# A change to a kernel

A Trainium2 kernel in raw Bass. Each change is traced through the code before it is run; then its result is given, and at the end why.

## The inputs

From the reference program:

~~~python
D_MODEL = 2048
BATCH = 1
SEQ = 128
DEPTH = 1
DEC_BATCH = 1
DEC_SEQ = 256
PAST_LEN = 128
GRID_W = 64
MIX_W = D_MODEL
ML_HEADS = 4
ML_W = MIX_W // 2
ML_DH = ML_W // ML_HEADS
SSM_W = MIX_W - ML_W
SSM_P = 64
SSM_HEADS = SSM_W // SSM_P
SSM_N = 128
SSM_G = 2
SSM_R = SSM_HEADS // SSM_G
CONV_K = 5
CONV_CH = SSM_W + 2 * SSM_G * SSM_N
D_FF = 256 * ((8 * D_MODEL // 3 + 255) // 256)
CHUNK = 128
N_MOD = 9
EPS = 1e-6
COL_SIZES = (ML_W, ML_W, ML_W, ML_W, 2 * ML_HEADS, 2 * ML_HEADS, SSM_W, CONV_CH, 2 * SSM_HEADS)
COL_SPLITS = tuple(sum(COL_SIZES[:i + 1]) for i in range(len(COL_SIZES) - 1))
IN_W = sum(COL_SIZES)
kernel_name = "hybrid_mlstm_ssd_diffusion_step"
_drawn_inputs = setup_inputs
def setup_inputs(seed: int = 0) -> dict:
    key = jax.random.key(seed)
    ks = jax.random.split(key, 26)
    nrm = lambda k, shape, s: jax.random.normal(k, shape, jnp.float32) * s
    dt0 = jnp.exp(jax.random.uniform(ks[13], (DEPTH, 2, SSM_HEADS), jnp.float32, np.log(1e-3), np.log(1e-1)))
    gate_bias = nrm(ks[12], (DEPTH, 2, 2, ML_HEADS), 0.1)
    gate_bias = gate_bias.at[:, 1].add(jnp.linspace(3.0, 6.0, ML_HEADS, dtype=jnp.float32))
    return {
        'x_prompt': nrm(ks[0], (BATCH, SEQ, D_MODEL), 1.0),
        'x_sample': nrm(ks[1], (DEC_BATCH, DEC_SEQ, D_MODEL), 1.0),
        'state_mlstm_C': nrm(ks[2], (DEC_BATCH, DEPTH, 2, ML_HEADS, ML_DH, ML_DH), 0.5),
        'state_mlstm_n': nrm(ks[3], (DEC_BATCH, DEPTH, 2, ML_HEADS, ML_DH), 0.5),
        'state_mlstm_m': nrm(ks[4], (DEC_BATCH, DEPTH, 2, ML_HEADS), 1.0),
        'state_ssm': nrm(ks[5], (DEC_BATCH, DEPTH, 2, SSM_HEADS, SSM_P, SSM_N), 0.5),
        'c': nrm(ks[6], (DEC_BATCH, D_MODEL), 1.0),
        'c_ctx': nrm(ks[7], (D_MODEL,), 1.0),
        'w_ada': nrm(ks[8], (DEPTH, D_MODEL, N_MOD * D_MODEL), D_MODEL ** -0.5),
        'b_ada': nrm(ks[9], (DEPTH, N_MOD * D_MODEL), 0.02),
        'norm_g': 1.0 + nrm(ks[10], (DEPTH, 6, D_MODEL), 0.05),
        'w_in': nrm(ks[11], (DEPTH, D_MODEL, IN_W), D_MODEL ** -0.5),
        'gate_bias': gate_bias,
        'dt_bias': dt0 + jnp.log(-jnp.expm1(-dt0)),
        'a_log': jnp.log(jax.random.uniform(ks[14], (DEPTH, 2, SSM_HEADS), jnp.float32, 1.0, 16.0)),
        'd_skip': 1.0 + nrm(ks[15], (DEPTH, SSM_HEADS), 0.1),
        'conv_w': nrm(ks[16], (DEPTH, CONV_K, CONV_CH), CONV_K ** -0.5),
        'conv_b': nrm(ks[17], (DEPTH, CONV_CH), 0.02),
        'ml_norm_g': 1.0 + nrm(ks[18], (DEPTH, ML_W), 0.05),
        'ssm_norm_g': 1.0 + nrm(ks[19], (DEPTH, SSM_W), 0.05),
        'w_out': nrm(ks[20], (DEPTH, MIX_W, D_MODEL), MIX_W ** -0.5),
        'ffn_w_gate': nrm(ks[21], (DEPTH, 2, D_MODEL, D_FF), D_MODEL ** -0.5),
        'ffn_w_up': nrm(ks[22], (DEPTH, 2, D_MODEL, D_FF), D_MODEL ** -0.5),
        'ffn_w_down': nrm(ks[23], (DEPTH, 2, D_FF, D_MODEL), D_FF ** -0.5),
    }
def setup_inputs(seed=0):
    import zlib
    import numpy as np
    out = dict(_drawn_inputs(seed))
    spreads = {}
    factors = {}
    for name, (base, spread) in spreads.items():
        noise = np.random.default_rng([zlib.crc32(name.encode()), seed]).standard_normal(out[name].shape)
        drawn = base * np.exp(spread * noise) if base else spread * noise
        out[name] = __import__('jax').numpy.asarray(drawn.astype(out[name].dtype))
    for name, factor in factors.items():
        out[name] = (out[name] * factor).astype(out[name].dtype)
    return out
~~~

## The kernel

This version passes the check below. Parts that the changes do not touch are left out, as marked.

~~~python
from contextlib import ExitStack
import concourse.bass as bass
from concourse import mybir
ALU = mybir.AluOpType
ACT = mybir.ActivationFunctionType
F32 = mybir.dt.float32
F32R = mybir.dt.float32r
P = 128
D = 2048
KT = D // P
TOK_P, TOK_S = 128, 256
TOK = TOK_P + TOK_S
NCH = TOK // P
# ... lines 14 to 18 left out
SSM_W = D - ML_W
SSM_P = 64
SSM_H = SSM_W // SSM_P
SSM_N = 128
SSM_G = 2
# ... lines 24 to 34 left out
XBC_T = (SSM_W + 2 * SSM_G * SSM_N) // P
PK, PC = 4, 256
PW = PK * PC
NR, NS, AHEAD = 8, 4, 3
U = KT // PK
FFN_IT = D_FF // 512
# ... lines 41 to 58 stand in the diff
    main, ada = list(main), list(ada)
    assert body.count("m") == len(main) and body.count("a") == len(ada)
    return [(ada if kind == "a" else main).pop(0) for kind in body]
def ada_units(n, strips=None):
    return [("a" if strips is None or k < strips else "b", k, q) for k in range(n) for q in range(U)]
def ffn_pieces(n, part):
    if part == "tail":
        return [("d", 0, q) for q in range(DOWN)]
    main = [(kind, s, q) for kind, s in (("g", 0), ("d", 0), ("u", 0), ("g", 1), ("u", 1)) for q in range(DOWN if kind == "d" else U)]
# ... lines 68 to 74 stand in the diff
    if n == 0 and part == "loop":
# ... lines 76 to 98 stand in the diff
OUT_PARTS = (0, 2, 3, 1)
OUT_UNITS = [("A", t, OUT_PARTS[:3]) for t in range(4)] + [("F", 4, OUT_PARTS)] + [("B", t, OUT_PARTS[3:]) for t in range(4)]
OUT_UNITS += [("F", t, OUT_PARTS) for t in range(5, 8)]
MIX_UNITS += OUT_UNITS
SLOTS = [(kind, t, q, u, q == parts[0], q == parts[-1]) for u, (kind, t, parts) in enumerate(MIX_UNITS) for q in parts]
# ... lines 104 to 111 left out
FFN1, LOOP1, TAIL1, P_GATES, P_MIX, FFN2, EARLY2, LOOP2, TAIL2, TOTAL = [
    sum(len(x) for x in _PHASES[:n + 1]) for n in range(len(_PHASES))]
P_PART = [{"first": FFN1, "loop": LOOP1}, {"first": FFN2, "early": EARLY2, "loop": LOOP2}]
GATE_STEPS = [(P_GATES + j, *piece) for j, piece in enumerate(GATE_PIECES)]
KINDS = [k for part in _PHASES for k in part]
MAIN = [p for p, k in enumerate(KINDS) if k not in "ab"]
# ... lines 118 to 124 left out
N_HI = counts(lambda p: p in M_OF)
# ... lines 126 to 145 stand in the diff
TOK_UNITS = (0, 2, 3, 4, 5)
GATE_AT = {3: 0, 5: 1, 9: 2, 12: 3, 17: 4}
SSM_STEPS = [(g, c, d, n) for g in range(SSM_G) for n, (c, d) in enumerate(STEPS)]
PAIRS = ((0, 1), (2, 3), (5, 4))
# ... lines 150 to 215 left out
V_CONVW, V_BADA, V_CCTX, V_C = 128, 256, 400, 416
VEC_ROWS = ((124, 0), (60, 128), (128, 256), (16, 384), (32, V_CCTX))
N_VEC = 7
N_COLS = 11
def at(const, i, per):
    return const if i is None else i * per + const
def of_piece(table, p, i, per, each=1):
# ... lines 223 to 230 left out
    def link(self, ins):
        ins.then_inc(self.sem, 1)
        self.n += 1
        self.eng.wait_ge(self.sem, self.n)
def hybrid_step(nc, A):
    with ExitStack() as ctx:
        def sb(name, shape, dt=F32):
            return ctx.enter_context(nc.sbuf_tensor(name, shape, dt))
# ... lines 239 to 248 left out
        w_raw = sb("w_raw", [P, NR, PW])
        w_hi = sb("w_hi", [P, NS, PW], F32R)
        w_lo = sb("w_lo", [P, NS, PW], F32R)
        idn = sb("idn", [P, P])
        ones = sb("ones", [P, P])
        maskneg = sb("maskneg", [P, 2, P])
        vecT = sb("vecT", [P, 432])
        modT = sb("modT", [P, ADA_T, 2])
# ... lines 257 to 262 stand in the diff
        gcol = sb("gcol", [P, 16])
        dsk = sb("dsk", [P, SSM_H])
# ... lines 265 to 270 left out
        psum = [PS[:, b, :] for b in range(8)]
        def am(kb, n):
# ... lines 273 to 283 left out
        x_dia = am(17.5, TOK).rearrange("p (c t) -> p c t", c=NCH)
# ... lines 285 to 291 left out
        x_tok = y[:, :, :].rearrange("p k t -> p (k t)").rearrange("p (c n) -> p c n", c=NCH)
# ... lines 293 to 302 left out
        cols = am(15.125, 4 * NCH * P).rearrange("p (q c r) -> p q c r", q=4, c=NCH)
# ... lines 304 to 347 left out
        ada_clear, ada_row_ready = sem("ada_clear"), sem("ada_row_ready")
        ada_mac, ada_summed = sem("ada_mac"), sem("ada_summed")
        ada_cols, ada_done = sem("ada_cols"), sem("ada_done")
        const_ready, pool_step, dve_step = sem("const_ready"), sem("pool_step"), sem("dve_step")
        x_loaded, cond_loaded, vec_loaded, cols_loaded, gw_loaded = sem("x_loaded"), sem("cond_loaded"), sem("vec_loaded"), sem("cols_loaded"), sem("gw_loaded")
        vec_tr, vec_ready, c_ready = sem("vec_tr"), sem("vec_ready"), sem("c_ready")
        xt_tr, xT_ready = sem("xt_tr"), sem("xT_ready")
        x_ms, x_std, x_diag, x_spread, x_rows = sem("x_ms"), sem("x_std"), sem("x_diag"), sem("x_spread"), sem("x_rows")
# ... lines 356 to 359 left out
        y_zeroed, y_done, u_ready = sem("y_zeroed"), sem("y_done"), sem("u_ready")
# ... lines 361 to 384 left out
        def wait_pe(eng, p, i=None, per=0):
            eng.wait_ge(pe_piece, of_piece(N_PE, p, i, per))
        def wait_raw(eng, p, i=None, per=0):
            eng.wait_ge(raw_loaded[p % NR], at(16 * (p // NR + 1), i, 16 * per // NR))
# ... lines 389 to 397 left out
        w_ada = by_tile(A["w_ada"][0])
        w_gate = [by_tile(A["ffn_w_gate"][0, n]) for n in range(2)]
        w_up = [by_tile(A["ffn_w_up"][0, n]) for n in range(2)]
# ... lines 401 to 427 left out
        def ada_unit(n, part, k):
            return {"first": ADA_FIRST, "loop": UNIT_LOOP, "early": UNIT_LATE}[part] + k
        def summed(unit):
            return UNIT_SUMS <= unit < UNIT_MIX or unit >= UNIT_LATE
        def sums_before(unit):
            return unit - UNIT_SUMS - (ADA_MIX if unit >= UNIT_LATE else 0)
        ROOT_BANK = psum[5]
        def sum_bank(name):
# ... lines 436 to 443 stand in the diff
        def token_bank(cc, c):
            return (5, 0, 1)[c] if cc % 2 else 2 + c
        OUT_BLOCKS = [(c, cc) for c in range(NCH) for cc in range(4)]
        OUT_BANKS = (7, 6, 4, 3, 2)
# ... lines 448 to 451 left out
        def wait_evicted(eng, u):
            kind, t, _ = MIX_UNITS[u]
# ... lines 454 to 465 left out
        with nc.Block() as block:
            @block.sync
            def _(sp):
                def load(p, src, i=None, per=0, tiles=PK):
                    old = p - NR
                    if old >= 0 and KINDS[old] == "a":
                        wait_pe(sp, old, i, per)
                    elif old >= 0 and KINDS[old] == "b":
                        sp.wait_ge(ada_mac, of_piece(N_B, old, i, per, OPS_PIECE))
                    elif old >= 0:
                        wait_lo(sp, old, i, per)
                    dst = w_raw[:, p % NR, :].rearrange("p (k n) -> p k n", k=tiles)
# ... lines 478 to 483 stand in the diff
                def ffn_step(n, part, it0, i):
# ... lines 485 to 498 left out
                def ffn(n):
# ... lines 500 to 505 left out
                    for j in range(DOWN):
                        if n:
# ... lines 508 to 524 stand in the diff
                        load(p, block_of(w_in, COL_XBC + PC * XBC_ORDER[n], q))
# ... lines 526 to 542 left out
            def _(pe):
# ... lines 544 to 548 left out
                def unit_piece(p, q, b0, i=None, per=0, fresh=None):
                    wait_lo(pe, p, i, per)
                    if fresh is not None:
                        wait_lo_tiles(pe, fresh, PK * (q + 1))
                    for f in range(2):
                        for k in range(PK):
# ... lines 555 to 570 stand in the diff
                        pe.wait_ge(ada_clear, 2)
                    pe.wait_ge(ada_mac, at(OPS_UNIT * (sums_before(unit) + 1), i, OPS_UNIT * each))
                    pe.wait_ge(ada_done, at(unit, i, each))
                    for f in range(2):
                        for g in range(2):
                            r = 32 * (2 * f + g)
# ... lines 577 to 590 stand in the diff
                def square_sum(name, k):
                    base, count = SQ[name]
                    pe.wait_ge(sq_ready, base + k + 1)
                    if k == 0 and base:
                        pe.wait_ge(std_ready, SQ_ORDER.index(name))
                    pe.matmul(sum_bank(name)[:, 0:TOK], ones[:, :], sq[:, (base + k) % 2, :], start=(k == 0),
                              stop=(k == KT - 1)).then_inc(ss_mm, 1)
                def added_sum(name):
# ... lines 599 to 601 left out
                    if base:
                        pe.wait_ge(std_ready, SQ_ORDER.index(name))
# ... lines 604 to 610 stand in the diff
                    for r in blocks:
                        n, col = VEC_ROWS[r]
                        last = pe.transpose(psum[4][:, col:col + n], vec_rows[0:n, r, :], idn[0:n, 0:n])
                    last.then_inc(vec_tr, 1)
# ... lines 615 to 648 stand in the diff
                        cc, half = divmod(j, 2)
                        wait_lo(pe, p, i, 0 if i is None else len(ffn_pieces(n, part)))
                        if j == 0:
                            pe.wait_ge(hid_lo_ready, at(4 * (FFN_IT * n + it + 1), i, 4))
# ... lines 653 to 666 left out
                    def down_piece(p, j, it, i=None, part=None):
# ... lines 668 to 675 left out
                        for f in range(2):
                            bank = (4 if j % 2 else 2) + f
                            for k in range(PK):
                                last = product(psum[bank][:, 0:TOK], slot(p), k * PC + f * P, hid_hi[:, k, :],
                                               hid_lo[:, k, :], k == 0, k == PK - 1)
                        last.then_inc(pe_piece, 1)
# ... lines 682 to 702 stand in the diff
                                pe.wait_ge(silu_ready, at(read, i, 4))
                            if kind == "u" and q == 0 and (s or first) and read:
                                pe.wait_ge(hid_ready, at(read, i, 4))
                            if n and q == 0 and not first and (kind, s) in (("u", 0), ("g", 1)):
                                pe.wait_ge(y_done, at(Y3_BASE + Y3_STEP * (it0 - 1) + (Y3_STEP if s else 3 * NCH), i, Y3_STEP))
                            elif kind == "u" and q == 0 and not first and n == 0:
                                pe.wait_ge(y_done, at(tiles_before + KT * (it0 - 1) + (KT if s else KT - 2), i, KT))
                            if kind == "d":
                                down_piece(p, q, it0 - 1, i, part)
# ... lines 712 to 720 stand in the diff
                    for part, it0, times in FFN_PARTS[n]:
# ... lines 722 to 726 left out
                    for j in range(DOWN):
                        down_piece(tail_of(n) + j, j, FFN_IT - 1)
                        if n == 0 and j == 0:
# ... lines 730 to 739 stand in the diff
# ... lines 740 to 743 left out
                        for c in range(NCH):
                            last = pe.transpose(psum[4 + f][:, P * c:P * c + P], src[:, P * c:P * c + P], idn[:, :])
                        last.then_inc(conv_tr, 1)
# ... lines 747 to 752 stand in the diff
                        continue
# ... lines 754 to 758 left out
                    if pending is not None:
                        ada_columns(pending)
                        pending = None
                    if q == U - 1 and n - 1 in TOK_UNITS:
                        conv_transposes(n - 1)
                def mix_piece(j):
                    kind, t, q, u, first, last = SLOTS[j]
# ... lines 766 to 962 left out
            def _(act):
# ... lines 964 to 967 left out
                def make_hi(p, i=None, per=0):
                    wait_raw(act, p, i, per)
                    if M_OF[p] >= NS:
                        wait_pe(act, MAIN[M_OF[p] - NS], i, per)
                    act.activation(w_hi[:, slot(p), :], w_raw[:, p % NR, :], ACT.Copy).then_inc(w_hi_ready, 1)
# ... lines 973 to 1063 left out
                def first_tiles(pair):
                    hi_of(0, (2 * pair, 2 * pair + 1))
                for t in range(KT):
                    act.wait_ge(xt_tr, t + 1)
                    act.activation(xT[:, t, :], psum[2 + t % 2][:, 0:TOK], ACT.Copy).then_inc(xT_ready, 1)
# ... lines 1069 to 1082 stand in the diff
                    square("x1", k, xT[:, k, :])
# ... lines 1084 to 1140 left out
                def load_rows(n):
                    g, c, d, step = SSM_STEPS[n]
                    r = ROW_SS[d] + 8 * g
                    act.wait_ge(rows_stored, 16)
                    if n >= 2:
                        act.wait_ge(ss_y, n - 1)
                    act.dma_start(seg[:, n % 2, :, :], row_wait[r:r + 8, P * c:P * c + P].partition_broadcast(P)).then_inc(seg_loaded, 16)
# ... lines 1148 to 1276 left out
            def _(dve):
                own = Tally(dve, dve_step)
                link = own.link
                def norm_coefs(stage, k0=0, n=KT):
                    t = KT * (3 * stage + 1) + k0
                    g = vecT[:, V_NORM + 2 * stage * KT + k0:V_NORM + 2 * stage * KT + k0 + n].unsqueeze(2).broadcast_to((P, n, 2))
                    link(dve.scalar_tensor_tensor(out=coefA[:, k0:k0 + n, :], in0=modT[:, t:t + n, :], scalar=1.0, in1=g,
                                                  op0=ALU.add, op1=ALU.mult))
# ... lines 1285 to 1306 left out
                def odd_low(stage, k):
                    dve.wait_ge(xn_hi_ready, KT * stage + k + 1)
                    dve.wait_ge(xt_done, KT * stage + k + 1)
                    for grp, (t0, t1) in enumerate(GROUPS):
                        last = dve.scalar_tensor_tensor(out=xn_lo[:, k, t0:t1], in0=xt[:, k % 4, t0:t1],
                                                        scalar=modT[:, 3 * stage * KT + k, grp:grp + 1],
                                                        in1=xn_hi[:, k, t0:t1].bitcast(F32), op0=ALU.add, op1=ALU.subtract)
                    last.then_inc(xn_lo_odd, 1)
# ... lines 1315 to 1338 left out
                def add_square(name, k):
# ... lines 1340 to 1342 left out
                        dve.tensor_copy(sq_acc, sq[:, (base + k) % 2, :]).then_inc(sq_added, 1)
# ... lines 1344 to 1354 stand in the diff
                        dve.wait_ge(ada_done, UNIT_SUMS)
                    for k in range(PK):
# ... lines 1357 to 1369 left out
                def ada_sums_out(unit, i=None, each=0):
# ... lines 1371 to 1382 stand in the diff
                    for c in range(NCH):
# ... lines 1384 to 1397 left out
                def ffn(n):
# ... lines 1399 to 1421 left out
                    def hidden(p_end, it, s, i, per):
                        wait_pe(dve, p_end, i, per)
                        for f in range(2):
                            m = 4 * (FFN_IT * n + it) + 2 * s + f
                            dve.wait_ge(silu_ready, at(m + 1, i, 4))
                            if m >= 2:
                                dve.wait_ge(hid_lo_ready, at(m - 1, i, 4))
# ... lines 1429 to 1454 stand in the diff
                                hidden(p, it0, s, i, per)
                            for what, b in events.get(done, ()):
# ... lines 1457 to 1487 left out
                def x_root():
                    dve.wait_ge(x_loaded, 32)
                    for c in range(NCH):
                        for b in range(4):
                            last = dve.bn_stats(x_stats[:, c, b, :], x_tok[:, c, 512 * b:512 * b + 512])
                    link(last)
                    for c in range(NCH):
                        last = dve.bn_aggr(x_aggr[:, c, :], x_stats[:, c, :, :].rearrange("p b n -> p (b n)"))
                    link(last)
                    link(dve.tensor_tensor(x_sqs[:, 0, :], x_aggr[:, :, 0], x_aggr[:, :, 0], ALU.mult))
                    dve.tensor_tensor(x_sqs[:, 0, :], x_sqs[:, 0, :], x_aggr[:, :, 1], ALU.add).then_inc(x_ms, 1)
                    dve.wait_ge(x_std, 1)
# ... lines 1500 to 1536 stand in the diff
                def gate_part(m):
                    if m == 0:
                        wait_pe(dve, next(p for p, *piece in GATE_STEPS if piece == ["x", -1, U - 1]))
# ... lines 1540 to 1620 left out
                def to_tok(n):
                    for f in range(2):
                        m = 2 * TOK_UNITS.index(n) + f
                        dve.wait_ge(conv_tr, m + 1)
                        c0 = f * P if n == UNIT_B else 2 * P * XBC_ORDER[n] + f * P
                        dst = (bm_tok if n == UNIT_B else xs_tok)[:, :, c0:c0 + P]
                        dve.tensor_copy(dst, psum[4 + f][:, 0:TOK].rearrange("p (c n) -> p c n", c=NCH)).then_inc(tok_ready, 1)
# ... lines 1628 to 1634 stand in the diff
                    if pending is not None:
                        ada_store(pending)
                        pending = None
# ... lines 1638 to 1911 left out
            def _(pool):
# ... lines 1913 to 1918 left out
                def make_lo(p, i=None, per=0):
                    pool.wait_ge(w_hi_ready, of_piece(N_HI, p, i, per))
                    pool.tensor_tensor(w_lo[:, slot(p), :], w_raw[:, p % NR, :], w_hi[:, slot(p), :].bitcast(F32),
                                       ALU.subtract).then_inc(w_lo_ready, 1)
                def even_low(stage, tiles=range(0, KT, 2)):
                    for k in tiles:
                        pool.wait_ge(xn_hi_ready, KT * stage + k + 1)
                        pool.tensor_tensor(xn_lo[:, k, :], xt[:, k % 4, :], xn_hi[:, k, :].bitcast(F32), ALU.subtract).then_inc(xn_lo_even, 1)
# ... lines 1927 to 1969 left out
                link(pool.affine_select(out=idn[:, :], in_=idn[:, :], compare_op=ALU.not_equal, fill=1.0, base=0,
                                        pattern=[[-1, P]], channel_multiplier=1))
# ... lines 1972 to 1977 stand in the diff
# ... lines 1978 to 1980 left out
                for d in range(2):
                    sign = -1 if d else 1
                    link(pool.affine_select(out=maskneg[:, d, :], in_=maskneg[:, d, :], compare_op=ALU.is_ge, fill=MASKED, base=0,
# ... lines 1984 to 2001 stand in the diff
                make_lo(ahead(P_GATES))
# ... lines 2003 to 2096 left out
~~~

## The check

Each version is built for the chip and then run in the instruction-level simulator with its race detector on. The run must end, and the outputs must be finite and agree with the reference within bounds. A version can fail by a data race, a semaphore race, a deadlock, NaN or inf, wrong values, a read of memory that it has not written, or a refusal by the build. The simulator fills memory that was never written with NaN and refuses most reads of bytes that still belong to an earlier tile.

## Change 1, to the kernel above

~~~diff
--- before.py
+++ after.py
@@ -41,18 +41,18 @@
 DOWN = D // PC
 ADA_T = N_MOD * KT
 ADA_FIRST = KT
-ADA_LEAD = 6
+ADA_LEAD = 2
 ADA_STEPS = {"first": 0, "loop": 4, "early": 2}
-ADA_MIX = 2
+ADA_PASS, ADA_MIX = 4, 2
 FFN_PARTS = [[("first", 0, 1), ("loop", 1, FFN_IT - 1)], [("first", 0, 1), ("early", 1, 4), ("loop", 5, FFN_IT - 5)]]
 UNIT_LOOP = ADA_FIRST + ADA_LEAD
-UNIT_SUMS = UNIT_LOOP - 1
+UNIT_SUMS = ADA_FIRST
 UNIT_MIX = UNIT_LOOP + 4 * (FFN_IT - 1)
-UNIT_LATE = UNIT_MIX + ADA_MIX
+UNIT_LATE = UNIT_MIX + ADA_PASS + ADA_MIX
 OPS_PIECE = 2 * PK
 OPS_UNIT = OPS_PIECE * U
 SPREAD_END = "amamamm"
-LEAD_BODY = "aaaaaamaaaamaaaaaaaaaaam" + SPREAD_END
+LEAD_BODY = "mmaaaaam" + SPREAD_END
 LOOP_BODY = "mmmam" + 5 * SPREAD_END
 EARLY_BODY = "mmm" + 4 * "ammam" + 9 * "m"
 def spread(main, ada, body):
@@ -68,7 +68,7 @@
     if part == "first":
         main = [(kind, 0, q) for q in range(0 if n else U - 1, U) for kind in "gu"] + main[-2 * U if n else -U - 1:]
     if n == 0:
-        return spread(main, ada_units(ADA_LEAD, ADA_LEAD - 1) if part == "first" else ada_units(4, 0), LEAD_BODY if part == "first" else LOOP_BODY)
+        return spread(main, ada_units(ADA_LEAD, 0) if part == "first" else ada_units(4, 0), LEAD_BODY if part == "first" else LOOP_BODY)
     return spread(main, ada_units(2, 0), EARLY_BODY) if part == "early" else main
 def sum_events(n, part):
     events, done = {}, 0
@@ -76,23 +76,29 @@
         events[0] = [("cols", -1)]
     for kind, s, q in ffn_pieces(n, part):
         if kind == "b" and q == U - 1:
-            for m, what in ((done + 1, "sums"), (done + 2, "cols")):
+            lag = 2 if part == "first" and s == 0 else 1
+            for m, what in ((done + lag, "sums"), (done + lag + 1, "cols")):
                 events.setdefault(m, []).append((what, s))
         done += kind not in "ab"
     assert all(what == "cols" and m == done for m in events if m >= done for what, _ in events[m])
     return {m: events[m] for m in events if m < done}
-START_LOAD = {5: ("g", 0, 0), 6: ("u", 0, 0), 7: ("g", 1, 0), 8: ("g", 0, 1), 9: ("u", 0, 1), 10: ("g", 1, 1),
-              12: ("g", 0, 2), 13: ("u", 0, 2), 14: ("g", 1, 2)}
-START_MAIN = {(v + 1, 2): piece for v, piece in START_LOAD.items()}
-START_PAIRS = {4: 0, 5: 1, 6: 2, 8: 3, 10: 4, 12: 5, 14: 6}
+WIDE = [(0, 4, 0), (4, 4, 8), (8, 2, 4), (10, 2, 12), (12, 2, 6), (14, 2, 14)]
+WIDE_OF = {v: (h, c) for v, h, c in WIDE}
+ADA_PIECES = [(v, q) for v, h, _ in WIDE for q in range(4 * h)]
+GROUP_PIECES = [(kind, s, q) for q in range(U - 1) for kind, s in (("g", 0), ("u", 0), ("g", 1))]
+MAIN_LOAD = (32, 36, 40, 44, 48, 52, 55, 57, 59)
+MAIN_EXEC = (37, 41, 45, 49, 53, 57, 60, 63, 63)
 START_PIECES, START_ORDER = [], []
-for v in range(ADA_FIRST):
-    START_PIECES += [("a", v, q) for q in range(U)] + [piece for at_, piece in START_LOAD.items() if at_ == v]
-    for q in range(U):
-        START_ORDER += [("a", v, q)] + [piece for at_, piece in START_MAIN.items() if at_ == (v, q)]
+for n, (v, q) in enumerate(ADA_PIECES):
+    START_PIECES += [("a", v, q)] + [piece for at_, piece in zip(MAIN_LOAD, GROUP_PIECES) if at_ == n]
+    START_ORDER += [("a", v, q)] + [piece for at_, piece in zip(MAIN_EXEC, GROUP_PIECES) if at_ == n]
 START_AT = {piece: p for p, piece in enumerate(START_PIECES)}
-N_START = len(START_LOAD)
-GATE_PIECES = spread([("x", n, q) for q in range(U) for n in (-1, 0)] + [("x", n, q) for n in range(1, XBC_T // 2) for q in range(U)], ada_units(ADA_MIX), U * "m" + ADA_MIX * U * "am" + (XBC_T // 2 - ADA_MIX) * U * "m")
+N_START = len(GROUP_PIECES)
+MIX_ADA = [("a", ADA_PASS + k, q) for k in range(ADA_MIX) for q in range(U)]
+GATE_PIECES = spread([("x", n, q) for q in range(U) for n in (-1, 0)] + [("x", n, q) for n in range(1, XBC_T // 2) for q in range(U)], MIX_ADA, U * "m" + ADA_MIX * U * "am" + (XBC_T // 2 - ADA_MIX) * U * "m")
+PASS_PIECES = [("a", 0, q) for q in range(4 * ADA_PASS)]
+GATE_ORDER = PASS_PIECES + GATE_PIECES
+GATE_PIECES = GATE_PIECES[:AHEAD] + PASS_PIECES + GATE_PIECES[AHEAD:]
 MIX_UNITS = [("z", t, range(U)) for t in range(4)] + [("o", t, range(U)) for t in range(4)]
 MIX_UNITS += [(col, h, range(U)) for h in range(HEADS) for col in "qkv"]
 UNIT_QKV, UNIT_OUT = 8, 8 + 3 * HEADS
@@ -126,20 +132,23 @@
 N_PE = counts(lambda p: KINDS[p] != "b")
 for n, piece in enumerate(START_ORDER):
     N_PE[START_AT[piece]] = n + 1
+for n, piece in enumerate(GATE_ORDER):
+    N_PE[P_GATES + GATE_PIECES.index(piece)] = N_PE[P_GATES - 1] + n + 1
 N_B = counts(lambda p: KINDS[p] == "b")
 N_LO = counts(lambda p: p in M_OF)
 ROW_ML = (0, 64)
 ROW_SS = (32, 96)
 SCAN = ((0, 64), (64, 128))
 MASKED = -1e30
-WAKE_Y, WAKE_X = 20, 34
+WAKE_Y, WAKE_X, WAKE_PASS = 20, 34, 8
 STEPS = ((0, 0), (0, 1), (1, 0), (2, 1), (2, 0), (1, 1))
 N_STATE = 4
 FIRST_VISIT = (0, 2, 3)
-ADA_START = [ADA_FIRST // 2 * (v % 2) + v // 2 for v in range(ADA_FIRST)]
-def first_tile(v, q):
-    t = U * v + q - 2
-    return t if 0 <= t < KT else None
+PREPARE = [("t", 0), ("w", 0), ("t", 1), ("w", 1), ("t", 2), ("t", 3), ("w", 2), ("w", 3), ("w", 4), ("t", 4), ("t", 5), ("w", 5), ("w", 6), ("w", 7), ("w", 8),
+           ("t", 6), ("w", 9), ("t", 7), ("w", 10)]
+CLEAR_AT = (2, 3, 6, 7)
+FIRST_TILE = 2
+X_LOAD = 0
 ROOT_TILE = 10
 XBC_ORDER = (4, 5, 0, 1, 2, 3)
 UNIT_B, UNIT_C = 0, 1
@@ -257,6 +266,8 @@
         cT = sb("cT", [P, KT, 2])
         ada_row = sb("ada_row", [P, PC])
         sel = sb("sel", [P, 2])
+        sel2 = sb("sel2", [P, 2, 2])
+        SEL = {1: sel[:, :], 2: sel2[:, :, :], 4: idn[:, :].rearrange("p (h r) -> p h r", h=4)[:, :, 0:2]}
         coefA = sb("coefA", [P, KT, 2])
         coefG = sb("coefG", [P, KT, 2])
         eps = sb("eps", [P, 1])
@@ -436,8 +447,13 @@
             return psum[4 if name == "y2" else 0]
         def gate_bank(n, part, s):
             return 4 if n == 0 and part == "first" and s else 0
+        ADA_SEQ = [v for v, _, _ in WIDE] + [UNIT_MIX] + [UNIT_MIX + ADA_PASS + k for k in range(ADA_MIX)]
         def ada_bank(unit):
-            return psum[6 + unit % 2]
+            return psum[6 + ADA_SEQ.index(unit) % 2]
+        def ada_wide(unit):
+            return ADA_PASS if unit == UNIT_MIX else WIDE_OF[unit][0] if unit in WIDE_OF else 1
+        def ada_free(unit):
+            return unit if unit >= UNIT_MIX else ADA_SEQ[ADA_SEQ.index(unit) - 1]
         Y2_BASE = KT * FFN_IT
         Y3_BASE = KT * (FFN_IT + 1)
         Y3_STEP = 4 * NCH
@@ -478,6 +494,9 @@
                     sp.dma_start(dst, src).then_inc(raw_loaded[p % NR], 16)
                 def block_of(w, c0, q):
                     return w[:, PK * q:PK * q + PK, bass.ds(c0, PC)]
+                def load_rows(p, unit, q, h):
+                    n = PK // h
+                    load(p, w_ada[:, n * q:n * q + n, PC * unit:PC * (unit + h)], tiles=n)
                 def load_wide(p, j, k0, i=None, per=0):
                     src = w_down[1][:, bass.ds(k0 + 2 * (j % 2), 2), 512 * (j // 2):512 * (j // 2) + 512]
                     load(p, src, i, per, 2)
@@ -508,17 +527,19 @@
                             load_wide(tail_of(n) + j, j, D_FF // P - PK)
                         else:
                             load(tail_of(n) + j, w_down[n][:, D_FF // P - PK:, PC * j:PC * j + PC])
-                sp.dma_start(x_tok[:, 0, :], A["x_prompt"][0]).then_inc(x_loaded, 16)
-                sp.dma_start(x_tok[:, 1:3, :], A["x_sample"][0].rearrange("(c p) n -> p c n", p=P)).then_inc(x_loaded, 16)
                 for p, (kind, v, q) in enumerate(START_PIECES):
-                    if p == 3:
-                        sp.wait_ge(x_loaded, 32)
-                    load(p, block_of(w_ada, ADA_START[v] * PC, q) if kind == "a" else block_of(w_gate[0] if kind == "g" else w_up[0], PC * v, q))
+                    if p == X_LOAD:
+                        sp.dma_start(x_tok[:, 0, :], A["x_prompt"][0]).then_inc(x_loaded, 16)
+                        sp.dma_start(x_tok[:, 1:3, :], A["x_sample"][0].rearrange("(c p) n -> p c n", p=P)).then_inc(x_loaded, 16)
+                    if kind == "a":
+                        load_rows(p, WIDE_OF[v][1], q, WIDE_OF[v][0])
+                    else:
+                        load(p, block_of(w_gate[0] if kind == "g" else w_up[0], PC * v, q))
                 ffn(0)
                 sp.wait_ge(gw_ready, 1)
                 for p, kind, n, q in GATE_STEPS:
                     if kind == "a":
-                        load(p, block_of(w_ada, (UNIT_MIX + n) * PC, q))
+                        load_rows(p, UNIT_MIX + n, q, ada_wide(UNIT_MIX + n))
                     elif n < 0:
                         load(p, gw_pad[:, PK * q:PK * q + PK, :])
                     else:
@@ -555,16 +576,18 @@
                             last = product(psum[b0 + f][:, 0:TOK], slot(p), k * PC + f * P, xn_hi[:, PK * q + k, :],
                                            xn_lo[:, PK * q + k, :], q == 0 and k == 0, q == U - 1 and k == PK - 1)
                     last.then_inc(pe_piece, 1)
-                def ada_piece(p, q, unit, i=None, per=0):
-                    wait_raw(pe, p, i, per)
+                def ada_piece(p, q, unit):
+                    h = ada_wide(unit)
+                    n = PK // h
+                    wait_raw(pe, p)
                     if q == 0:
-                        if unit in (0, 1):
+                        if unit in (WIDE[0][0], WIDE[1][0]):
                             pe.wait_ge(ada_clear, 1)
-                        if unit >= 2:
-                            pe.wait_ge(ada_done, unit if unit == UNIT_MIX else unit - 1)
-                    for k in range(PK):
-                        last = pe.matmul(ada_bank(unit)[32 * k:32 * k + 2, 0:PC], cT[:, PK * q + k, :],
-                                         w_raw[:, p % NR, k * PC:k * PC + PC], start=(q == 0), stop=(q == U - 1))
+                        else:
+                            pe.wait_ge(ada_done, ada_free(unit))
+                    for s in range(PK):
+                        last = pe.matmul(ada_bank(unit)[32 * s:32 * s + 2, 0:PC], cT[:, n * q + s // h, :],
+                                         w_raw[:, p % NR, s * PC:s * PC + PC], start=(q == 0), stop=(q == KT // n - 1))
                     last.then_inc(pe_piece, 1)
                 def ada_sum_rows(unit, i=None, each=0):
                     if unit == UNIT_LATE:
@@ -577,14 +600,15 @@
                             last = pe.matmul(psum[7][r:r + 1, 0:P], ones[:, 0:1], ada_sums[:, g, P * f:P * f + P], start=True, stop=True)
                     last.then_inc(ada_summed, 1)
                 def ada_columns(unit, i=None, each=0):
-                    pe.wait_ge(ada_row_ready, at(unit + 1, i, each))
+                    h = ada_wide(unit)
+                    pe.wait_ge(ada_row_ready, at(unit + h, i, each))
                     if summed(unit):
                         pe.matmul(psum[7][:, PC:PC + 4], ada_row[:, 0:P], idn[:, 0:P:32], start=True, stop=True).then_inc(ada_cols, 1)
                         return
                     for f in range(2):
-                        last = pe.matmul(ada_bank(unit)[:, PC + 2 * f:PC + 2 * f + 2], ada_row[:, P * f:P * f + P], sel[:, :],
+                        last = pe.matmul(ada_bank(unit)[:, PC + 2 * h * f:PC + 2 * h * f + 2 * h], ada_row[:, P * f:P * f + P], SEL[h],
                                          start=True, stop=True)
-                    last.then_inc(ada_cols, 1)
+                    last.then_inc(ada_cols, h)
                 def stay_awake(n):
                     for _ in range(n):
                         pe.matmul(psum[1][:, 0:P], ones[:, :], ones[:, :], start=True, stop=True)
@@ -604,7 +628,7 @@
                     pe.matmul(sum_bank(name)[:, 0:TOK], ones[:, :], sq_acc, start=True, stop=False).then_inc(ss_mm, 1)
                     for k in range(last, KT):
                         square_sum(name, k)
-                    if name in ("y1", "y2"):
+                    if name == "y2":
                         stay_awake(WAKE_Y)
                 pe.wait_ge(const_ready, 1)
                 def vectors(blocks):
@@ -615,34 +639,38 @@
                 pe.wait_ge(cond_loaded, 32)
                 vectors((4,))
                 pe.wait_ge(c_ready, 2)
-                for v in range(ADA_FIRST):
-                    for q in range(U):
-                        ada_piece(START_AT["a", v, q], q, v)
-                        if v and q == 1:
-                            ada_columns(v - 1)
-                        if v == 0 and q == U - 1:
-                            pe.wait_ge(vec_loaded, 16 * N_VEC)
-                            pe.wait_ge(vec_ready, 1)
-                            vectors((0, 1, 2, 3))
-                        if (v, q) in START_MAIN:
-                            kind, s, part = START_MAIN[v, q]
+                pending = None
+                for n, (v, q) in enumerate(ADA_PIECES):
+                    ada_piece(START_AT["a", v, q], q, v)
+                    if pending is not None:
+                        ada_columns(pending)
+                        pending = None
+                    if q == 4 * WIDE_OF[v][0] - 1:
+                        pending = v
+                    if n == U - 1:
+                        pe.wait_ge(vec_loaded, 16 * N_VEC)
+                        pe.wait_ge(vec_ready, 1)
+                        vectors((0, 1, 2, 3))
+                    if n == len(ADA_PIECES) - 1:
+                        ada_columns(pending)
+                    for at_, (kind, s, part) in zip(MAIN_EXEC, GROUP_PIECES):
+                        if at_ == n:
                             pe.wait_ge(xT_ready, KT)
                             pe.wait_ge(x_rows, 1)
                             unit_piece(START_AT[kind, s, part], part, 4 * s if kind == "g" else 2, fresh=0)
-                        t = first_tile(v, q)
-                        if t is None:
-                            continue
-                        if t == 0:
-                            pe.wait_ge(x_loaded, 32)
-                        if t >= 2:
-                            pe.wait_ge(xT_ready, t - 1)
-                        for c in range(NCH):
-                            last = pe.transpose(psum[2 + t % 2][:, P * c:P * c + P], x_tok[:, c, P * t:P * t + P], idn[:, :])
-                        last.then_inc(xt_tr, 1)
-                        if t == ROOT_TILE:
-                            pe.wait_ge(x_diag, 1)
-                            pe.matmul(ROOT_BANK[:, 0:TOK], ones[:, :], x_dia[:, :, :].rearrange("p c t -> p (c t)"), start=True, stop=True).then_inc(x_spread, 1)
-                ada_columns(ADA_FIRST - 1)
+                    t = n - FIRST_TILE
+                    if not 0 <= t < KT:
+                        continue
+                    if t == 0:
+                        pe.wait_ge(x_loaded, 32)
+                    if t >= 2:
+                        pe.wait_ge(xT_ready, t - 1)
+                    for c in range(NCH):
+                        last = pe.transpose(psum[2 + t % 2][:, P * c:P * c + P], x_tok[:, c, P * t:P * t + P], idn[:, :])
+                    last.then_inc(xt_tr, 1)
+                    if t == ROOT_TILE:
+                        pe.wait_ge(x_diag, 1)
+                        pe.matmul(ROOT_BANK[:, 0:TOK], ones[:, :], x_dia[:, :, :].rearrange("p c t -> p (c t)"), start=True, stop=True).then_inc(x_spread, 1)
                 def ffn(n):
                     tiles_before = KT * (FFN_IT * n) + (KT if n else 0)
                     def wide_piece(p, j, it, i=None, part=None):
@@ -682,21 +710,9 @@
                     def step(part, it0, i):
                         per, pieces = step_of(n, part, i)
                         first = i is None
-                        pending = None
                         events, done = sum_events(n, part), 0
                         for p, kind, s, q in pieces:
                             if kind == "b":
-                                if pending is not None:
-                                    ada_columns(pending, i)
-                                    pending = None
-                                continue
-                            if kind == "a":
-                                ada_piece(p, q, ada_unit(n, part, s), i, per)
-                                if q == 1 and pending is not None:
-                                    ada_columns(pending, i)
-                                    pending = None
-                                if q == U - 1:
-                                    pending = ada_unit(n, part, s)
                                 continue
                             read = 4 * (FFN_IT * n + it0) + 2 * s
                             if kind == "g" and q == 0 and read:
@@ -712,9 +728,6 @@
                             else:
                                 fresh = (2 if n else 0) if first and (kind, s) == ("g", 0) else None
                                 unit_piece(p, q, gate_bank(n, part, s) if kind == "g" else 2, i, per, fresh)
-                            if pending is not None:
-                                ada_columns(pending, i)
-                                pending = None
                             for what, b in events.get(done, ()):
                                 (ada_sum_rows if what == "sums" else ada_columns)(ada_unit(n, part, b), i, ADA_STEPS[part])
                             done += 1
@@ -730,10 +743,16 @@
                             ada_columns(UNIT_MIX - 1)
                     if n == 0:
                         added_sum("y1")
+                def pass_pieces(q0, q1):
+                    for p, kind, n, q in GATE_STEPS:
+                        if kind == "a" and n == 0 and q0 <= q < q1:
+                            ada_piece(p, q, UNIT_MIX)
                 ffn(0)
+                pass_pieces(0, NR)
                 for k in range(KT):
                     square_sum("x1", k)
-                stay_awake(WAKE_X)
+                pass_pieces(NR, 4 * ADA_PASS)
+                stay_awake(WAKE_PASS)
                 def conv_transposes(n):
                     for f in range(2):
                         m = 2 * TOK_UNITS.index(n) + f
@@ -747,6 +766,10 @@
                 pending = None
                 for p, kind, n, q in GATE_STEPS:
                     if kind == "a":
+                        if n == 0:
+                            continue
+                        if n == ADA_PASS and q == 0:
+                            ada_columns(UNIT_MIX)
                         ada_piece(p, q, UNIT_MIX + n)
                         if q == U - 1:
                             pending = UNIT_MIX + n
@@ -1069,14 +1092,11 @@
                     if t == 3:
                         act.wait_ge(x_ms, 1)
                         act.activation(x_sqs[:, 1, :], x_sqs[:, 0, :], ACT.Sqrt, bias=eps[:, 0:1]).then_inc(x_std, 1)
-                for v in range(ADA_FIRST):
-                    if v in START_PAIRS:
-                        first_tiles(START_PAIRS[v])
-                    if v in START_LOAD:
-                        make_hi(START_AT[START_LOAD[v]])
-                first_tiles(KT // 2 - 1)
-                for p in MAIN[N_START:N_START + 2]:
-                    make_hi(p)
+                for kind, k in PREPARE:
+                    if kind == "t":
+                        first_tiles(k)
+                    else:
+                        make_hi(MAIN[k])
                 ffn(0)
                 for k in range(KT):
                     wait_x(act, 0, k)
@@ -1344,11 +1364,11 @@
                     else:
                         dve.wait_ge(*SQ_USED[base + k - 1])
                         dve.tensor_tensor(sq_acc, sq_acc, sq[:, (base + k) % 2, :], ALU.add).then_inc(sq_added, 1)
-                def ada_rows_out(p, unit, i=None, per=0):
-                    wait_pe(dve, p, i, per)
+                def ada_rows_out(p, unit):
+                    wait_pe(dve, p)
                     if unit:
                         dve.wait_ge(ada_cols, unit)
-                    dve.tensor_copy(ada_row[:, :], ada_bank(unit)[:, 0:PC]).then_inc(ada_row_ready, 1)
+                    dve.tensor_copy(ada_row[:, :], ada_bank(unit)[:, 0:PC]).then_inc(ada_row_ready, ada_wide(unit))
                 def ada_mac_piece(p, q, i, per):
                     wait_raw(dve, p, i, per)
                     if KINDS[p] == "b" and q == 0 and i is None:
@@ -1371,12 +1391,21 @@
                     dve.wait_ge(ada_summed, at(sums_before(unit) + 1, i, each))
                     dve.tensor_copy(ada_row[:, 0:P], psum[7][:, 0:P]).then_inc(ada_row_ready, 1)
                 def ada_store(unit, i=None, each=0, t0=None):
-                    dve.wait_ge(ada_cols, at(unit + 1, i, each))
+                    h = ada_wide(unit)
+                    dve.wait_ge(ada_cols, at(unit + h, i, each))
                     if t0 is None:
                         t0 = 2 * unit if i is None else i * (2 * each) + 2 * unit
-                    bias = vecT[:, bass.ds(t0 + V_BADA, 2)].unsqueeze(2).broadcast_to((P, 2, 2))
-                    dve.tensor_tensor(modT[:, bass.ds(t0, 2), :], (psum[7] if summed(unit) else ada_bank(unit))[:, PC:PC + 4].rearrange("p (f g) -> p f g", f=2),
-                                      bias, ALU.add).then_inc(ada_done, 1)
+                    bank = psum[7] if summed(unit) else ada_bank(unit)
+                    if h == 1:
+                        bias = vecT[:, bass.ds(t0 + V_BADA, 2)].unsqueeze(2).broadcast_to((P, 2, 2))
+                        dve.tensor_tensor(modT[:, bass.ds(t0, 2), :], bank[:, PC:PC + 4].rearrange("p (f g) -> p f g", f=2),
+                                          bias, ALU.add).then_inc(ada_done, 1)
+                        return
+                    for f in range(2):
+                        bias = vecT[:, V_BADA + t0 + f:V_BADA + t0 + 2 * h:2].unsqueeze(2).broadcast_to((P, h, 2))
+                        last = dve.tensor_tensor(modT[:, t0 + f:t0 + 2 * h:2, :],
+                                                 bank[:, PC + 2 * h * f:PC + 2 * h * f + 2 * h].rearrange("p (h g) -> p h g", h=h), bias, ALU.add)
+                    last.then_inc(ada_done, h)
                 def finished(cc):
                     base = Y3_BASE + Y3_STEP * (FFN_IT - 1) + NCH * cc
                     cols_ = slice(512 * cc, 512 * cc + 512)
@@ -1429,26 +1458,11 @@
                             dve.tensor_tensor(hidf[:, f, :], sg[:, f, :], psum[2 + f][:, 0:TOK], ALU.mult).then_inc(hid_ready, 1)
                     def step(part, it0, i):
                         per, pieces = step_of(n, part, i)
-                        pending = None
                         events, done = sum_events(n, part), 0
                         for p, kind, s, q in pieces:
                             if kind == "b":
-                                if pending is not None:
-                                    ada_store(pending, i)
-                                    pending = None
                                 ada_mac_piece(p, q, i, per)
                                 continue
-                            if kind == "a":
-                                if q == 1 and pending is not None:
-                                    ada_store(pending, i)
-                                    pending = None
-                                if q == U - 1:
-                                    pending = ada_unit(n, part, s)
-                                    ada_rows_out(p, pending, i, per)
-                                continue
-                            if pending is not None:
-                                ada_store(pending, i)
-                                pending = None
                             if kind == "d":
                                 add_down(p, q, it0 - 1, i, per)
                             if kind == "u" and q == U - 1:
@@ -1500,37 +1514,34 @@
                     link(dve.reciprocal(x_sqs[:, 2, :], x_sqs[:, 1, :]))
                     dve.tensor_tensor(x_dia[:, :, :], idn[:, :].unsqueeze(1).broadcast_to((P, NCH, P)),
                                       x_sqs[:, 2, :].unsqueeze(2).broadcast_to((P, NCH, P)), ALU.mult).then_inc(x_diag, 1)
-                def first_tiles(pair):
-                    dve.wait_ge(ada_done, 2 * pair + 2)
-                    norm_coefs(0, 2 * pair, 2)
-                    for k in (2 * pair, 2 * pair + 1):
+                def first_tiles(k0, n, after):
+                    dve.wait_ge(ada_done, after)
+                    norm_coefs(0, k0, n)
+                    for k in range(k0, k0 + n):
                         scaled(0, k)
-                    odd_low(0, 2 * pair + 1)
-                for v in range(ADA_FIRST):
-                    if v == 1:
-                        x_root()
-                    if v == min(START_PAIRS):
+                        if k % 2:
+                            odd_low(0, k)
+                dve.wait_ge(vec_tr, 2)
+                for c0, c1 in ((0, 124), (128, 188)):
+                    dve.tensor_copy(vecT[:, c0:c1], psum[4][:, c0:c1])
+                dve.tensor_copy(vecT[:, V_BADA:V_CCTX], psum[4][:, V_BADA:V_CCTX]).then_inc(vec_ready, 1)
+                dve.wait_ge(vec_ready, 2)
+                x_root()
+                for v, h, c in WIDE:
+                    ada_rows_out(START_AT["a", v, 4 * h - 1], v)
+                    if v == WIDE[1][0]:
                         dve.wait_ge(x_spread, 1)
                         dve.wait_ge(xT_ready, KT)
                         dve.tensor_copy(x_root_rows, ROOT_BANK[:, 0:TOK]).then_inc(x_rows, 1)
                         dve.wait_ge(x_rows, 1)
-                    if v:
-                        ada_store(v - 1, t0=2 * ADA_START[v - 1])
-                    if v == 0:
-                        dve.wait_ge(vec_tr, 2)
-                        for c0, c1 in ((0, 124), (128, 188)):
-                            dve.tensor_copy(vecT[:, c0:c1], psum[4][:, c0:c1])
-                        dve.tensor_copy(vecT[:, V_BADA:V_CCTX], psum[4][:, V_BADA:V_CCTX]).then_inc(vec_ready, 1)
-                        dve.wait_ge(vec_ready, 2)
-                    if v in START_PAIRS:
-                        first_tiles(START_PAIRS[v])
-                    ada_rows_out(START_AT["a", v, U - 1], v)
-                ada_store(ADA_FIRST - 1, t0=2 * ADA_START[-1])
-                first_tiles(KT // 2 - 1)
+                    ada_store(v, t0=2 * c)
+                    if c >= KT // 2:
+                        first_tiles(2 * c - KT, 2 * h, v + h)
                 ffn(0)
                 dve.wait_ge(ada_done, UNIT_MIX)
                 post_norm(0, "y1")
                 pre_norm(1, "x1")
+                ada_rows_out(next(p for p, *piece in GATE_STEPS if piece == ["a", 0, 4 * ADA_PASS - 1]), UNIT_MIX)
                 def both(rows_of):
                     for d in range(2):
                         yield d, rows_of[d]
@@ -1628,7 +1639,9 @@
                 pending = None
                 for p, kind, n, q in GATE_STEPS:
                     if kind == "a":
-                        if q == U - 1:
+                        if n == ADA_PASS and q == 0:
+                            ada_store(UNIT_MIX)
+                        if n and q == U - 1:
                             pending = UNIT_MIX + n
                             ada_rows_out(p, pending)
                         continue
@@ -1972,6 +1985,8 @@
                 link(pool.tensor_tensor(sel[:, :], idn[:, 0:2], idn[:, 32:34], ALU.add))
                 link(pool.tensor_tensor(sel[:, :], sel[:, :], idn[:, 64:66], ALU.add))
                 link(pool.tensor_tensor(sel[:, :], sel[:, :], idn[:, 96:98], ALU.add))
+                even, odd = (idn[:, 64 * e:64 * e + 64].rearrange("p (h r) -> p h r", h=2)[:, :, 0:2] for e in range(2))
+                link(pool.tensor_tensor(sel2[:, :, :], even, odd, ALU.add))
                 link(pool.memset(ones[:, :], 1.0))
                 link(pool.memset(gcol[:, :], 0.0))
                 link(pool.memset(gcol[:, 1:2], 1.0))
@@ -1984,18 +1999,19 @@
                                             pattern=[[sign, P]], channel_multiplier=-sign))
                 pool.memset(eps[:, :], EPS).then_inc(const_ready, 1)
                 pad_gates()
-                for v in range(ADA_FIRST):
-                    if v in START_PAIRS:
-                        even_low(0, (2 * START_PAIRS[v],))
-                    if v in START_LOAD:
-                        make_lo(START_AT[START_LOAD[v]])
-                    if v == max(START_LOAD):
-                        pool.wait_ge(xt_tr, KT)
-                        pool.wait_ge(x_ms, 1)
-                        pool.memset(y[:, :, :], 0.0).then_inc(y_zeroed, 1)
-                even_low(0, (KT - 2,))
-                for p in MAIN[N_START:N_START + 2]:
-                    make_lo(p)
+                for kind, k in PREPARE:
+                    if kind == "t":
+                        even_low(0, (2 * k,))
+                    else:
+                        make_lo(MAIN[k])
+                    if kind == "w" and k in CLEAR_AT:
+                        part = CLEAR_AT.index(k)
+                        if part == 0:
+                            pool.wait_ge(xt_tr, KT)
+                            pool.wait_ge(x_ms, 1)
+                        last = pool.memset(y[:, 4 * part:4 * part + 4, :], 0.0)
+                        if part == 3:
+                            last.then_inc(y_zeroed, 1)
                 ffn(0)
                 update(0)
                 even_low(1, range(0, 12, 2))
~~~

### Trace

1. The diff, in order.
 - Constants: `ADA_LEAD` 6→2, new `ADA_PASS` = 4, `UNIT_SUMS = ADA_FIRST`, `UNIT_LATE` adds `ADA_PASS`, new `LEAD_BODY`.
 - `sum_events`: lag 2 for unit 0 of "first".
 - `WIDE`, `ADA_PIECES`, `GROUP_PIECES`, `MAIN_LOAD`, `MAIN_EXEC`: start order and raw ring.
 - `GATE_PIECES`/`GATE_ORDER`: 16 pass pieces; `N_PE` is renumbered.
 - `PREPARE`, `CLEAR_AT`: ACT/Pool start order, `y` cleared in quarters.
 - `sel2`, `SEL`: new column selectors.
 - `ADA_SEQ`, `ada_bank`, `ada_wide`, `ada_free`: banks 6 and 7.
 - SP: `load_rows`. PE: `ada_piece`, `ada_columns`, start loop, `pass_pieces`. DVE: `ada_rows_out`, `ada_store`, start loop. "a" branches leave the FFN steps. Pool builds `sel2`.

2. Constants. `D_FF` = 5632, so `FFN_IT` = 11. `UNIT_LOOP` = 18, `UNIT_SUMS` = 16, `UNIT_MIX` = 18+40 = 58, `UNIT_LATE` = 58+4+2 = 64. Four early trips of 2 units end at 72 = `ADA_T`/2. Before the change: 22, 21, 62, 64. `LEAD_BODY` has 7 m and 8 a. The part has 2+5 = 7 main pieces and 2·4 ada pieces, so the assert in `spread` holds.

3. Events of "first". Unit 0 ends at done = 2, giving sums at 4 and cols at 5. Unit 1 ends at done = 5, giving sums at 6 and cols at 7 = the total, left to the loop's ("cols", -1), unit 17. The assert holds. Could b(1,0) overwrite `ada_sums` before PE has summed unit 0? The rest of `ada_mac_piece` is left out, so this stays open. If DVE does wait there, PE reaches its sum after u(1,1), whose raw slot needs only b(0,1), so that wait would end.

4. Wide layout. For h = 4, n = 1: sixteen pieces; block s of `w_raw` is unit part s, multiplied by `cT[:, q]`. For h = 2, n = 2: eight pieces; block s is tile s//2, part s%2. Output rows are 32s+g. `SEL[4]` picks 32h+g; `sel2` adds 32h+g and 64+32h+g, matching s%2. `stop` falls at q = 15 and q = 7. The four blocks lie in different quadrants, so by the Trainium skill's PSUM page their `first_mm` clears do not touch each other. Column f, part h, lands in tile t0+2h+f through the stepped `modT` slice. The values are right. The moving operand is [P, h, 2] against an output [P, 2h]: the element counts agree, and whether the builder compares shapes is not printed.

5. Start banks. `ADA_SEQ` = 0, 4, 8, 10, 12, 14, 58, 62, 63, banks 6 and 7 in turn. Unit 8 waits `ada_done` ≥ 4, which is unit 0's store (+4); unit 10 waits 8; 12 waits 10; 14 waits 12. Each is the store of the bank's last owner. Rows, cols and done all rise by h and reach 16. The shift columns for c = 0, 4, 6 precede scale c = 8, 12, 14, so `first_tiles(0,8,8)`, `(8,4,12)` and `(12,4,16)` find their data.

6. Start ring. Main pieces are p = 33, 38, 43, 48, 53, 58, 62, 65, 68 of 73. Does a load wait for something later? p = 41 waits lo of p33: `w0` follows t0, which needs the store at `ada_done` 8, which needs the columns issued at n = 32. That piece is loaded. p = 61 waits `w4`, which waits PE's first main piece at n = 37, needing tiles 0..3 only. `w5` follows t4 and t5, which need columns(10) at n = 48. p = 76 waits `w8`, which waits the main piece at n = 53. t6 and t7 need columns(14) at n = 63, issued before the last two main pieces, and those need tiles up to 11. No cycle. The `y` clears wait for `xt_tr` ≥ KT and `x_ms`, so `x_tok` is already read.

7. The pass. The loads are three x, sixteen a, then x. Loads 8..10 wait lo of the three x pieces, which lie in the AHEAD window. PE runs q 0..7, the squares of x1, then q 8..15. ACT squares x1 directly after `ffn(0)`; the fourth x piece at index 19 waits PE on index 11, after those squares. `N_PE` counts the pass first, as PE issues it. Unit 58 waits `ada_done` ≥ 58 = 16+2+40; its store adds 4, and unit 62 waits 62. This closes.

8. Summed units. `summed(unit)` is true for 16..57 and for ≥ 64. That is 42 units before the late ones. The unchanged line reads `return unit - UNIT_SUMS - (ADA_MIX if unit >= UNIT_LATE else 0)`. Does it give 42 for unit 64? It gives 64-16-2 = 46. Units 58..63 are six unsummed units, but only `ADA_MIX` = 2 is subtracted. Before the change it gave 64-21-2 = 41, and units 21..61 are 41, which was exact.

9. Follow it into "early" of FFN 2, trip 0. PE's `ada_sum_rows(64)` runs `pe.wait_ge(ada_mac, at(OPS_UNIT * (sums_before(unit) + 1), ...))` = 32·47 = 1504. SP's use of `N_B` with `OPS_PIECE` fixes `ada_mac` at 8 per b piece. "first" has 8 b pieces and the loop 160, so 168·8 = 1344. Trip 0 of early has eight more, at most 1408.

10. Can DVE run ahead and supply the missing 96? Its sums event for unit 64 calls `ada_sums_out`, with `dve.wait_ge(ada_summed, at(sums_before(unit) + 1, ...))` = 47. Only PE's `last.then_inc(ada_summed, 1)` raises that, and it stands at 42. DVE stops within trip 0 with `ada_mac` ≤ 1408, and PE stops below 1504. Neither can free the other. Units 16..57 are below `UNIT_LATE` and use unit-16, which is right, so the first FFN passes this point.

11. Ranking. The open points are the left-out ordering of `ada_sums` in "first" and the operand shape in `ada_columns`; neither is shown to fail. The count in step 8 holds on every schedule and leaves PE and DVE waiting on each other in the first early trip of the second FFN. The forecast is a deadlock.

Verdict before the run: it deadlocks (chance of passing: 3 in 100).

### Result

The version deadlocked.

~~~text
DeadlockException: Deadlock detected!
simulate(): machine quiescent with 8 timeline(s) still parked — deadlock:
  Core 0: DVE waits for PE, PE waits for DVE.
  The program has branches, so an instruction said to be still to come may never run.
  Core 0: DVE is stuck at I-14283 (TensorCopy, kernel.py:1392): ada_summed (Sem114) is 42 and must be >= 47. PE I-8360 (Matmult, kernel.py:600) would add 1, but comes 4 instructions after I-15842, where PE is stuck; 1 more instruction would add to it.
  Core 0: PE is stuck at I-15842 (FusedRegOps, just before kernel.py:600): ada_mac (Sem113) is 1384 and must be >= 1504. DVE I-14068 (TensorScalarPtr, kernel.py:1386) adds 1 on each pass of its loop, and DVE is stuck in that loop at I-14283; 63 more instructions would add to it.
  Core 0: SP is stuck at I-15813 (FusedRegOps, just before kernel.py:494): ada_mac (Sem113) is 1384 and must be >= 1392. DVE I-14068 (TensorScalarPtr, kernel.py:1386) adds 1 on each pass of its loop, and DVE is stuck in that loop at I-14283; 63 more instructions would add to it.
  Core 0: PL is stuck at I-15539 (TensorTensor, kernel.py:1934): w_hi_ready (Sem108) is 434 and must be >= 435. ACT I-11125 (Activation, kernel.py:995) adds 1 on each pass of its loop, and ACT is stuck in that loop at I-11195; 52 more instructions would add to it.
  Core 0: ACT is stuck at I-11195 (Activation, kernel.py:995): pe_piece (Sem110) is 518 and must be >= 519. PE I-8
~~~

## Trying a fix

Steps 8 to 10 found this fault. DVE stands at `ada_summed` 42 and needs 47; PE stands at `ada_mac` 1384 and needs 1504 = 32·47. `sums_before` must subtract `ADA_PASS` too, giving 42 for unit 64; both waits read it, so one line serves both.

~~~diff
--- before.py
+++ after.py
@@ -442,5 +442,5 @@
             return UNIT_SUMS <= unit < UNIT_MIX or unit >= UNIT_LATE
         def sums_before(unit):
-            return unit - UNIT_SUMS - (ADA_MIX if unit >= UNIT_LATE else 0)
+            return unit - UNIT_SUMS - (ADA_PASS + ADA_MIX if unit >= UNIT_LATE else 0)
         ROOT_BANK = psum[5]
         def sum_bank(name):
~~~

For unit 64 PE now waits for `ada_mac` ≥ 32·43 = 1376, which the reported 1384 already meets, and its sum raises `ada_summed` to the 43 that DVE needs. Later units rise by one in step. Units 16 to 57 are unchanged. The patch adds no buffer and no instruction. What remains is a fault that the deadlock hid, in the later early trips or in the values compared at the end. Chance of passing: 88 in 100.

The patched version passed the check.

The run confirms that both waits of unit 64 and of the later early units are now met, and that the outputs agree in the simulator; the patched version was not run on a chip. The patch cures the fault: it corrects the count, adds no order and gives up nothing of the change. The printed lines show no other place that subtracts the gap. The run does not settle how the left-out lines order `ada_sums`.

## Why change 1 failed

The deciding rule comes from the code: a wait must name a count that its producers can reach before they need the waiter. Before the change these lines were safe because the gap held exactly the `ADA_MIX` unsummed units that `sums_before` subtracts, so unit 64 gave 64-21-2 = 41, exact for units 21 to 61. A chip would hang as well, since both waits are real semaphore waits; that is not run.

The trace in hindsight. The forecast was right. Step 8 decided it, and steps 9 and 10 carried it to the two thresholds that the message prints. Step 9's "at most 1408" is a correct bound; the exact value is 1384, because the sums event comes after the fifth b piece of the trip.

Step 3 left the `ada_sums` ordering open on left-out lines, and step 4 left the operand shape in `ada_columns` open. The failing version was built and ran into the second FFN, and the patched version keeps both places and passes, so the check accepts them. The passing run meets no deadlock in the start ring of step 6 or the pass of step 7.

To carry over. When a change moves or adds units inside a range that a counting helper skips, recompute the helper at the first unit beyond the gap and compare it with the number of increments really posted, on both sides of the handshake.
